# A change to a kernel

A Trainium2 kernel in Tile. Each change is traced through the code before it is run; then its result is given, and at the end why.

## The inputs

From the reference program:

~~~python
D_MODEL = 2048
BATCH = 1
SEQ = 256
DEPTH = 2
HEAD_DIM = 128
GRID_W = 64
BLOCK = 128
EPS = 1e-6
NEG_INF = -1e30
NA_HEADS = 8
NA_WIN_R = 8
NA_WIN_C = 16
GQ_HEADS = 8
GKV_HEADS = 2
ROPE_BASE = 10000.0
DIL_GROUPS = ((128, 1), (512, 4), (2048, 16))
DIL_HEADS_PER_GROUP = 4
DIL_HEADS = 12
ALIBI_MAX_EXP = 8.0
WA = NA_HEADS * HEAD_DIM
WB_Q = GQ_HEADS * HEAD_DIM
WB_KV = GKV_HEADS * HEAD_DIM
WC = DIL_HEADS * HEAD_DIM
WC_OUT = DIL_HEADS_PER_GROUP * HEAD_DIM
SPLIT_SIZES = (WA, WA, WA, WB_Q, WB_KV, WB_KV, WC, WC, WC, WA, WB_Q, WC_OUT, 3 * D_MODEL)
N_IN = WA * 4 + WB_Q * 2 + WB_KV * 2 + WC * 3 + WC_OUT + 3 * D_MODEL
kernel_name = "hybrid_gated_parallel_encoder"
_drawn_inputs = setup_inputs
def setup_inputs(seed: int = 0) -> dict:
    key = jax.random.key(seed)
    ks = jax.random.split(key, 12)
    f32 = jnp.float32
    return {
        "x": jax.random.normal(ks[0], (BATCH, SEQ, D_MODEL), f32),
        "pre_norm_g": 1.0 + 0.02 * jax.random.normal(ks[1], (DEPTH, D_MODEL), f32),
        "w_in": jax.random.normal(ks[2], (DEPTH, D_MODEL, N_IN), f32) * D_MODEL ** -0.5,
        "b_gate": 0.1 * jax.random.normal(ks[3], (DEPTH, 3 * D_MODEL), f32),
        "q_norm_g": 1.0 + 0.02 * jax.random.normal(ks[4], (DEPTH, HEAD_DIM), f32),
        "k_norm_g": 1.0 + 0.02 * jax.random.normal(ks[5], (DEPTH, HEAD_DIM), f32),
        "rpb": 0.1 * jax.random.normal(ks[6], (DEPTH, NA_HEADS, 2 * NA_WIN_R - 1, 2 * NA_WIN_C - 1), f32),
        "w_branch_a": jax.random.normal(ks[7], (DEPTH, WA, D_MODEL), f32) * WA ** -0.5,
        "w_branch_b": jax.random.normal(ks[8], (DEPTH, WB_Q, D_MODEL), f32) * WB_Q ** -0.5,
        "w_branch_c": jax.random.normal(ks[9], (DEPTH, WC_OUT, D_MODEL), f32) * WC_OUT ** -0.5,
        "w_out": jax.random.normal(ks[10], (DEPTH, D_MODEL, D_MODEL), f32) * D_MODEL ** -0.5,
        "post_norm_g": 1.0 + 0.02 * jax.random.normal(ks[11], (DEPTH, D_MODEL), f32),
    }
def setup_inputs(seed=0):
    import zlib
    import numpy as np
    out = dict(_drawn_inputs(seed))
    spreads = {}
    factors = {'q_norm_g': 8.0, 'k_norm_g': 8.0}
    for name, (base, spread) in spreads.items():
        noise = np.random.default_rng([zlib.crc32(name.encode()), seed]).standard_normal(out[name].shape)
        drawn = base * np.exp(spread * noise) if base else spread * noise
        out[name] = __import__('jax').numpy.asarray(drawn.astype(out[name].dtype))
    for name, factor in factors.items():
        out[name] = (out[name] * factor).astype(out[name].dtype)
    return out
~~~

## The kernel

This version passes the check below.

~~~python
from collections import deque
from contextlib import ExitStack
import numpy as np
import concourse.bass as bass
import concourse.tile as tile
from concourse import mybir
from concourse._compat import with_exitstack
F32 = mybir.dt.float32
FR = mybir.dt.float32r
BF16 = mybir.dt.bfloat16
I32 = mybir.dt.int32
AF = mybir.ActivationFunctionType
ALU = mybir.AluOpType
AX = mybir.AxisListType
PSUM = bass.MemoryType.PSUM
DEPTH, SEQ, DM, HD = 2, 256, 2048, 128
P = 128
GRID_W = 64
EPS = 1e-6
SCALE = HD ** -0.5
NEG = -1e30
WARM = 11
N_U = 46
LA_RAW, LA_HI, LA_LO = 6, 3, 2
LAG = 6
class Blk:
    def __init__(self, w, nk, stat, evac, pre=None):
        self.w, self.nk, self.stat, self.evac, self.pre = w, nk, stat, evac, pre
        self.nc = nk // 2
        self.lag = False
        self.far = False
        self.before = {}
        self.after = {}
    def at(self, when, key, f):
        getattr(self, when).setdefault(key, []).append(f)
@with_exitstack
def trunk(ctx, tc, x, xT, wpack, wbr_a, wbr_b, wbr_c, wout, pre_g, qk_g, bgate, post_g, abias,
          ident_d, rope_d, dist_d, x1, out):
    nc = tc.nc
    const = ctx.enter_context(tc.tile_pool(name="const", bufs=1))
    up = ctx.enter_context(tc.tile_pool(name="up", bufs=N_U))
    work = ctx.enter_context(tc.tile_pool(name="work", bufs=2))
    small = ctx.enter_context(tc.tile_pool(name="small", bufs=4))
    mm = ctx.enter_context(tc.tile_pool(name="mm", bufs=4, space=PSUM))
    aux = ctx.enter_context(tc.tile_pool(name="aux", bufs=1, space=PSUM))
    ctx.enter_context(tc.manual_schedule())
    def U(name, shape, dt=F32):
        return up.tile([P] + shape, dt, name=name, tag="u")
    def f32(ap):
        return ap.bitcast(F32)
    def pair(name, shape):
        return U(name + "h", shape, FR), U(name + "l", shape, FR)
    X = {}
    def load_x(l, nb):
        src = x if l == 0 else x1
        t = U("x", [2, 512])
        nc.sync.dma_start(out=t, in_=src[:, :, nb * 512:(nb + 1) * 512].rearrange("t p n -> p t n"))
        X[nb] = t
    gpre = const.tile([P, DEPTH * 16], F32, name="gpre")
    ident = const.tile([P, P], F32, name="ident")
    rope_c = const.tile([P, 2, 2, P], F32, name="rope_c")
    mhalf = const.tile([P, 8], F32, name="mhalf")
    nc.gpsimd.memset(mhalf, -0.5)
    nc.scalar.activation(mhalf[:, 0:1], mhalf[:, 0:1], AF.Copy)
    warm = U("warm", [2, 512], BF16)
    nc.vector.memset(warm, 0.0)
    wps = mm.tile([P, 512], F32, name="acc")
    for _ in range(WARM):
        nc.tensor.matmul(wps, lhsT=warm[:, 0, 0:P], rhs=warm[:, 1], start=True, stop=True)
    evq, light, heavy, active = deque(), deque(), deque(), []
    flow = dict(cool=0, hold=True, slot=0, split=9)
    def later(g):
        light.append((flow["slot"], g))
    def step(g):
        return next(g, "end") != "end"
    def slot():
        n = 2
        flow["slot"] += 1
        while evq and n and not flow["hold"]:
            if not step(evq[0]):
                evq.popleft()
            n -= 1
        for g in list(active):
            if not step(g):
                active.remove(g)
        if light and light[0][0] < flow["slot"]:
            g = light.popleft()[1]
            if step(g):
                active.append(g)
        elif heavy and not flow["cool"]:
            cool, g = heavy.popleft()
            flow["cool"] = cool
            if step(g):
                active.append(g)
        flow["cool"] = max(0, flow["cool"] - 1)
    def rsqrt(v, n):
        y = small.tile([P, n], F32, name="rs_y")
        nc.gpsimd.tensor_tensor(out=y, in0=v, in1=mhalf[:, :n], op=ALU.pow)
        return y
    def split(src, h, lo, scale=1.0):
        nc.scalar.activation(h, src, AF.Copy, scale=scale)
        if isinstance(scale, float) and scale == 1.0:
            nc.vector.tensor_tensor(out=lo, in0=src, in1=f32(h), op=ALU.subtract)
        else:
            nc.vector.scalar_tensor_tensor(lo, src, scale, f32(h), op0=ALU.mult, op1=ALU.subtract)
    def four_T(src):
        tp = aux.tile([P, 4, P], F32, name="tp", bufs=2)
        for j in range(4):
            nc.tensor.transpose(tp[:, j, :], src(j), ident)
        return tp
    def mm3(out_, lhs, rhs, first, last):
        (lh, ll), (rh, rl) = lhs, rhs
        nc.tensor.matmul(out_, lhsT=lh, rhs=rh, start=first, stop=False)
        nc.tensor.matmul(out_, lhsT=lh, rhs=rl, start=False, stop=False)
        nc.tensor.matmul(out_, lhsT=ll, rhs=rh, start=False, stop=last)
    stream = []
    st = dict(raw=0, hi=0, lo=0, done=-1)
    RAW, HI, LO = {}, {}, {}
    def emit_raw(i):
        b, kc = stream[i]
        if kc == 0 and b.pre:
            b.pre()
        t = U("raw", [2, 512])
        src = b.w[kc].rearrange("p (k n) -> p k n", k=2)
        if i < 2:
            for k in range(2):
                nc.sync.dma_start(out=t[:, k], in_=src[:, k])
        else:
            nc.sync.dma_start(out=t, in_=src)
        RAW[i] = t
    def emit_hi(i, ks=(slice(0, 2),)):
        HI[i] = U("wh", [2, 512], FR)
        for k in ks:
            nc.scalar.copy(HI[i][:, k], RAW[i][:, k])
    def emit_lo(i, ks=(slice(0, 2),)):
        LO[i] = U("wl", [2, 512], FR)
        for k in ks:
            nc.vector.tensor_tensor(out=LO[i][:, k], in0=RAW[i][:, k], in1=f32(HI[i][:, k]), op=ALU.subtract)
        del RAW[i]
    def ahead(i):
        n = len(stream)
        b = stream[i][0]
        la, room = (8, 13) if b.far else (0, 6)
        for key, la, room, f in (("raw", max(LA_RAW, la + 3), 99, emit_raw),
                                 ("hi", max(LA_HI, la + 1), room, emit_hi),
                                 ("lo", max(LA_LO, la), room - 1, emit_lo)):
            most = 9 if key == "raw" else flow["split"]
            while most and st[key] < min(i + 1 + la, n, st["done"] + 1 + room):
                f(st[key])
                st[key] += 1
                most -= 1
    def run_half(i, T, ps):
        b, kc = stream[i]
        wh, wl = HI[i], LO[i]
        c = slice(T * P, (T + 1) * P)
        for k in range(2):
            kt = kc * 2 + k
            h, lo, j = b.stat(kt)
            mm3(ps, (h[:, j, c], lo[:, j, c]), (wh[:, k], wl[:, k]), kt == 0, kt == b.nk - 1)
        if T == 1:
            del HI[i], LO[i]
            st["done"] = i
    prev = {}
    def layer(l):
        blocks = []
        HT, YT, MT, SZ = {}, {}, {}, {}
        S = {}
        QT, KT, V = {}, {}, {}
        before = dict(prev)
        def sq_step(nb, T):
            if "ss0" not in S:
                S["ss0"] = small.tile([P, 2, 4], F32, name="ss0", bufs=2)
            junk = work.tile([P, 512], F32, name="junk", bufs=1)
            nc.scalar.activation(junk, X[nb][:, T], AF.Square, accum_out=S["ss0"][:, T, nb:nb + 1])
        def stats():
            v = small.tile([P, 2], F32, name="v0")
            nc.vector.tensor_reduce(out=v, in_=S["ss0"], axis=AX.X, op=ALU.add)
            nc.vector.tensor_scalar(v, v, 1.0 / DM, EPS, op0=ALU.mult, op1=ALU.add)
            y = rsqrt(v, 2)
            r = small.tile([P, 4, 2], F32, name="rsx", bufs=2)
            nc.vector.tensor_copy(r[:, 0], y)
            nc.vector.tensor_scalar(r[:, 1], y, SCALE, None, op0=ALU.mult)
            nc.vector.tensor_scalar(r[:, 2], y, 0.5, None, op0=ALU.mult)
            nc.vector.scalar_tensor_tensor(r[:, 3], y, 1.0 / HD, y, op0=ALU.mult, op1=ALU.mult)
            for i, key in enumerate(("rs", "rss", "rsh", "rs2")):
                S[key] = [r[:, i, T:T + 1] for T in range(2)]
            S["rsh2"] = r[:, 2]
            flow["hold"] = False
        def gain(kt):
            return gpre[:, l * 16 + kt:l * 16 + kt + 1]
        def ht_x(nb, js):
            t = S["xT", nb]
            if nb not in HT:
                HT[nb] = pair("hT", [4, 256])
            for j in js:
                split(t[:, j], HT[nb][0][:, j], HT[nb][1][:, j], scale=gain(nb * 4 + j))
        def ht_psum(nb, T):
            if nb not in HT:
                HT[nb] = pair("hT", [4, 256])
            h, lo = HT[nb]
            tp = four_T(lambda j: X[nb][:, T, j * P:(j + 1) * P])
            c = slice(T * P, (T + 1) * P)
            t = work.tile([P, 4, P], F32, name="s", bufs=2)
            g = gpre[:, l * 16 + nb * 4:l * 16 + nb * 4 + 4]
            for j in range(4):
                nc.scalar.activation(t[:, j], tp[:, j], AF.Copy, scale=g[:, j:j + 1])
            split(t, h[:, :, c], lo[:, :, c])
        def stat_h(kt):
            h, lo = HT[kt // 4]
            return h, lo, kt % 4
        def stat_y(ub):
            def f(kt):
                h, lo = YT[ub[kt // 4]]
                return h, lo, kt % 4
            return f
        def stat_m(kt):
            h, lo = MT[kt // 4]
            return h, lo, kt % 4
        def proj(nb, evac, pre=None):
            b = Blk([wpack[l, nb, kc] for kc in range(8)], 16, stat_h, evac, pre)
            blocks.append(b)
            return b
        def tr_job(dst, tok, T, n=4):
            tp = aux.tile([P, 4, P], F32, name="tp", bufs=2)
            for j in range(n):
                nc.tensor.transpose(tp[:, j, :], tok[:, T, j * P:(j + 1) * P], ident)
            c = slice(T * P, (T + 1) * P)
            if isinstance(dst, tuple):
                split(tp[:, 0:n], dst[0][:, 0:n, c], dst[1][:, 0:n, c])
            else:
                nc.scalar.copy(dst[:, 0:n, c], tp[:, 0:n])
            yield
        def evac_qk(store, key, which, two):
            tok = {}
            def f(T, ps):
                if T == 0:
                    tok[0] = U("tok", [2, 512])
                    store[key] = pair("qk", [4, 256]) if two else U("qkT", [4, 256])
                nc.scalar.activation(tok[0][:, T], ps, AF.Copy, scale=S[which][T])
                later(tr_job(store[key], tok[0], T))
                yield
            return f
        def evac_v(key, two, then=None):
            def f(T, ps):
                if T == 0:
                    V[key] = pair("v", [2, 512]) if two else U("v", [2, 512])
                if two:
                    split(ps, V[key][0][:, T], V[key][1][:, T], scale=S["rs"][T])
                else:
                    nc.scalar.activation(V[key][:, T], ps, AF.Copy, scale=S["rs"][T])
                if then and T == 1:
                    then()
                yield
            return f
        def evac_z(key):
            tok = {}
            def f(T, ps):
                if T == 0:
                    tok[0] = U("tok", [2, 512])
                    SZ[key] = U("z", [4, 256])
                z = tok[0][:, T]
                nc.scalar.activation(z, ps, AF.Tanh, scale=S["rsh"][T])
                nc.vector.scalar_tensor_tensor(z, z, 1.0, ps, op0=ALU.add, op1=ALU.mult)
                later(tr_job(SZ[key], tok[0], T))
                yield
            return f
        def softmax(sc, p, n, w, f=None):
            nm = small.tile([P, n], F32, name="nm")
            nc.vector.tensor_reduce(out=nm, in_=sc, axis=AX.X, op=ALU.max, negate=True)
            if f is not None:
                nc.vector.tensor_tensor(out=nm, in0=nm, in1=f, op=ALU.mult)
            sm = small.tile([P, n], F32, name="sm")
            for i in range(n):
                nc.scalar.activation(p[:, i], sc[:, i], AF.Exp, bias=nm[:, i:i + 1],
                                     scale=1.0 if f is None else f[:, i:i + 1],
                                     accum_out=sm[:, i:i + 1])
            return sm
        def norm(p, sm, n, rsh):
            r = small.tile([P, n], F32, name="rsum")
            nc.vector.reciprocal(r, sm)
            nc.vector.tensor_tensor(out=r, in0=r, in1=rsh, op=ALU.mult)
            for i in range(n):
                nc.vector.tensor_scalar(p[:, i], p[:, i], r[:, i:i + 1], None, op0=ALU.mult)
        def gate(zb, hh, o, last):
            y = SZ[zb][:, hh]
            nc.vector.tensor_tensor(out=y, in0=o, in1=y, op=ALU.mult)
            if last:
                YT[zb] = pair("yT", [4, 256])
                split(SZ[zb], *YT[zb])
        def head_job(zb, hh, q, k, v, bias=None, f=None):
            sc = aux.tile([P, 2, 256], F32, name="sc")
            for T in range(2):
                c = slice(T * P, (T + 1) * P)
                mm3(sc[:, T], (q[0][:, c], q[1][:, c]), k, True, True)
            sp = U("sp", [2, 2, 256])
            s, p = sc, sp[:, 1]
            if bias is not None:
                s = sp[:, 0]
                nc.vector.tensor_tensor(out=s, in0=sc, in1=bias, op=ALU.add)
            sm = softmax(s, p, 2, 256, f=f)
            yield
            norm(p, sm, 2, S["rsh2"])
            yield
            tp = aux.tile([P, 2, 256], F32, name="tp", bufs=2)
            for T in range(2):
                for kk in range(2):
                    nc.tensor.transpose(tp[:, kk, T * P:(T + 1) * P], p[:, T, kk * P:(kk + 1) * P], ident)
            pp = U("pp", [2, 2, 256], FR)
            ph, pl = pp[:, 0], pp[:, 1]
            split(tp, ph, pl)
            yield
            o = aux.tile([P, 256], F32, name="o")
            for kk in range(2):
                mm3(o, v(kk), (ph[:, kk], pl[:, kk]), kk == 0, kk == 1)
            gate(zb, hh, o, hh == 3)
        def cols(pr, *ix):
            return pr[0][ix], pr[1][ix]
        ALL = slice(None)
        def job_a(u, hh, bias):
            q, k, v = QT["a", u], KT["a", u], V["a", u]
            d = slice(hh * P, (hh + 1) * P)
            return head_job(("a", u), hh, cols(q, ALL, hh), cols(k, ALL, hh),
                            lambda kk: cols(v, ALL, kk, d), bias=bias)
        def job_b(u, hh):
            d = slice(u * P, (u + 1) * P)
            return head_job(("b", u), hh, cols(QT["b", u], ALL, hh), cols(KT["b"], ALL, u),
                            lambda kk: cols(V["b"], ALL, kk, d), f=S["bf", u][:, hh])
        def job_c(hh, dist):
            q, k = [QT["c", g] for g in range(3)], [KT["c", g] for g in range(3)]
            v = [V["c", g] for g in range(3)]
            d = slice(hh * P, (hh + 1) * P)
            ps_ = []
            for T in range(2):
                c = slice(T * P, (T + 1) * P)
                sc = aux.tile([P, 1, 512], F32, name="sc")
                mm3(sc[:, 0, 0:256], cols(q[0], ALL, hh, c), cols(k[0], ALL, hh), True, True)
                for g in (1, 2):
                    nc.tensor.matmul(sc[:, 0, 128 + g * 128:256 + g * 128], lhsT=q[g][:, hh, c],
                                     rhs=k[g][:, hh, c], start=True, stop=True)
                sp = U("sp", [2, 1, 512])
                s, p = sp[:, 0], sp[:, 1]
                nc.vector.scalar_tensor_tensor(s[:, 0], dist[:, T], -(2.0 ** (-8.0 * (hh + 1) / 12)),
                                               sc[:, 0], op0=ALU.mult, op1=ALU.add)
                sm = softmax(s, p, 1, 512)
                ps_.append(p)
                yield
                norm(p, sm, 1, S["rsh"][T])
                if T == 0:
                    yield
            yield
            pp = U("pp", [2, 2, 256], FR)
            ph, pl = pp[:, 0], pp[:, 1]
            px = U("px", [2, 256])
            for T in range(2):
                c = slice(T * P, (T + 1) * P)
                tp = four_T(lambda j: ps_[T][:, 0, j * P:(j + 1) * P])
                split(tp[:, 0:2], ph[:, :, c], pl[:, :, c])
                nc.scalar.copy(px[:, :, c], tp[:, 2:4])
                yield
            o = aux.tile([P, 256], F32, name="o")
            for kk in range(2):
                mm3(o, cols(v[0], ALL, kk, d), (ph[:, kk], pl[:, kk]), kk == 0, False)
            for T in range(2):
                c = slice(T * P, (T + 1) * P)
                for g in (1, 2):
                    nc.tensor.matmul(o[:, c], lhsT=v[g][:, T, d], rhs=px[:, g - 1, c],
                                     start=False, stop=T == 1 and g == 2)
            gate(("c", 0), hh, o, hh == 3)
        def a_unit(u):
            bias = {}
            def pre():
                for i in range(2):
                    b = U("abias", [2, 2, 256])
                    nc.sync.dma_start(out=b, in_=abias[l, u, i].rearrange("p (h t k) -> p h t k", h=2, t=2))
                    bias[i] = b
            def go():
                for hh in range(4):
                    heavy.append((2, job_a(u, hh, bias[hh // 2][:, hh % 2])))
            proj(18 + u, evac_z(("a", u)))
            proj(0 + u, evac_qk(QT, ("a", u), "rss", True))
            proj(2 + u, evac_qk(KT, ("a", u), "rs", True))
            proj(4 + u, evac_v(("a", u), True, go), pre=pre)
        def b_tables():
            gq = U("gq", [4, P])
            nc.sync.dma_start(out=gq, in_=bass.AP(tensor=qk_g.tensor, offset=qk_g.offset + l * 4 * P,
                                                  ap=[[0, P], [P, 4], [1, P]]))
            tb = U("ropeg", [4, 2, P])
            for i in range(4):
                nc.gpsimd.tensor_tensor(out=tb[:, i], in0=rope_c[:, i % 2],
                                        in1=gq[:, i:i + 1, :].to_broadcast([P, 2, P]), op=ALU.mult)
            S["rope"] = tb
        def rope(dst, ps, T, n, which):
            tb = S["rope"]
            ct, sn = tb[:, 2 * which, T], tb[:, 2 * which + 1, T]
            nc.vector.tensor_tensor(out=dst.rearrange("p (h d) -> p h d", h=n),
                                    in0=ps.rearrange("p (h d) -> p h d", h=n),
                                    in1=ct[:, None, :].to_broadcast([P, n, P]), op=ALU.mult)
            yield
            tm = work.tile([P, 512], F32, name="s", bufs=2)[:, :n * P]
            v5 = lambda ap: ap.rearrange("p (h a s i) -> p h a s i", h=n, a=2, s=2)
            s4 = sn.rearrange("p (a s i) -> p a s i", a=2, s=2)
            for s in range(2):
                nc.vector.tensor_tensor(out=v5(tm)[:, :, :, s, :], in0=v5(ps)[:, :, :, 1 - s, :],
                                        in1=s4[:, None, :, s, :].to_broadcast([P, n, 2, 32]), op=ALU.mult)
            nc.vector.tensor_tensor(out=dst, in0=dst, in1=tm, op=ALU.add)
            yield
        def head_norm(ps, T, n):
            ss = small.tile([P, n], F32, name="hss")
            for i in range(n):
                junk = work.tile([P, 512], F32, name="junk", bufs=1)
                nc.scalar.activation(junk[:, :P], ps[:, i * P:(i + 1) * P], AF.Square,
                                     accum_out=ss[:, i:i + 1])
            nc.vector.tensor_scalar(ss, ss, S["rs2"][T], EPS, op0=ALU.mult, op1=ALU.add)
            return rsqrt(ss, n)
        def evac_qb(u):
            tok = {}
            def f(T, ps):
                if T == 0:
                    tok[0] = U("tok", [2, 512])
                    S["bf", u] = small.tile([P, 4, 2], F32, name="bf", bufs=2)
                    QT["b", u] = pair("qk", [4, 256])
                y = head_norm(ps, T, 4)
                yield from rope(tok[0][:, T], ps, T, 4, 0)
                nc.vector.tensor_scalar(S["bf", u][:, :, T], y, S["rss"][T], None, op0=ALU.mult)
                later(tr_job(QT["b", u], tok[0], T))
            return f
        def evac_kvb(T, ps):
            if T == 0:
                vb, kb = U("vb", [2, 2, 256], FR), U("kb", [2, 2, 256], FR)
                V["b"] = vb[:, 0], vb[:, 1]
                KT["b"] = kb[:, 0], kb[:, 1]
                S["kb"] = U("tok", [2, 256])
            tok = S["kb"]
            split(ps[:, 256:512], V["b"][0][:, T], V["b"][1][:, T], scale=S["rs"][T])
            y = head_norm(ps, T, 2)
            yield from rope(tok[:, T], ps[:, 0:256], T, 2, 1)
            f = small.tile([P, 2], F32, name="kf")
            nc.vector.tensor_scalar(f, y, S["rs"][T], None, op0=ALU.mult)
            for i in range(2):
                t = tok[:, T, i * P:(i + 1) * P]
                nc.scalar.activation(t, t, AF.Copy, scale=f[:, i:i + 1])
            later(tr_job(KT["b"], tok, T, n=2))
            if T == 1:
                for u in range(2):
                    for hh in range(4):
                        heavy.append((2, job_b(u, hh)))
        def go_c():
            dist = U("dist", [2, 512])
            nc.sync.dma_start(out=dist, in_=dist_d)
            for hh in range(4):
                heavy.append((4, job_c(hh, dist)))
        def merge(nb):
            G, BG = {}, {}
            def pre(i):
                def f():
                    BG[i] = work.tile([P, 512], F32, name="bg", bufs=3)
                    nc.sync.dma_start(out=BG[i], in_=bass.AP(
                        tensor=bgate.tensor, offset=bgate.offset + l * 6144 + i * 2048 + nb * 512,
                        ap=[[0, P], [1, 512]]))
                return f
            def evac_g(i):
                def f(T, ps):
                    if T == 0:
                        G[i] = U("g", [2, 512])
                    g = G[i][:, T]
                    nc.vector.scalar_tensor_tensor(g, ps, S["rs"][T], BG[i], op0=ALU.mult, op1=ALU.add)
                    nc.scalar.activation(g, g, AF.Tanh, scale=0.5)
                    yield
                return f
            def mt_job(T):
                if nb not in MT:
                    MT[nb] = pair("mT", [4, 256])
                h, lo = MT[nb]
                c = slice(T * P, (T + 1) * P)
                tp = four_T(lambda j: G[0][:, T, j * P:(j + 1) * P])
                split(tp, h[:, :, c], lo[:, :, c], scale=0.5)
                yield
            def evac_p(i):
                def f(T, ps):
                    nc.vector.scalar_tensor_tensor(G[i][:, T], G[i][:, T], 1.0, ps, op0=ALU.add, op1=ALU.mult)
                    if i:
                        nc.vector.tensor_tensor(out=G[0][:, T], in0=G[0][:, T], in1=G[i][:, T], op=ALU.add)
                    if i == 1:
                        later(mt_job(T))
                    yield
                return f
            for i in range(3):
                proj(23 + 4 * i + nb, evac_g(i), pre=pre(i))
            for i, w, nk, ub in ((0, wbr_a, 8, (("a", 0), ("a", 1))), (2, wbr_c, 4, (("c", 0),)),
                                 (1, wbr_b, 8, (("b", 0), ("b", 1)))):
                blocks.append(Blk([w[l, nb, kc] for kc in range(nk // 2)], nk, stat_y(ub), evac_p(i)))
        OG, PG, R3 = {}, {}, {}
        def x_new(nb, T):
            nc.vector.scalar_tensor_tensor(X[nb][:, T], OG[nb][:, T], R3[T], X[nb][:, T],
                                           op0=ALU.mult, op1=ALU.add)
            dst = out if l == DEPTH - 1 else x1
            nc.sync.dma_start(out=dst[T, :, nb * 512:(nb + 1) * 512], in_=X[nb][:, T])
        def out_block(nb):
            def pre():
                PG[nb] = work.tile([P, 512], F32, name="bg", bufs=3)
                nc.sync.dma_start(out=PG[nb], in_=bass.AP(
                    tensor=post_g.tensor, offset=post_g.offset + l * DM + nb * 512, ap=[[0, P], [1, 512]]))
                load_x(l, nb)
            def evac(T, ps):
                if nb == 0 and T == 0:
                    S["ss3"] = small.tile([P, 2, 4], F32, name="ss3", bufs=2)
                if T == 0:
                    OG[nb] = U("og", [2, 512])
                junk = work.tile([P, 512], F32, name="junk", bufs=1)
                nc.scalar.activation(junk, ps, AF.Square, accum_out=S["ss3"][:, T, nb:nb + 1])
                nc.vector.tensor_tensor(out=OG[nb][:, T], in0=ps, in1=PG[nb], op=ALU.mult)
                if nb == 3:
                    v = small.tile([P, 1], F32, name="v3")
                    nc.vector.tensor_reduce(out=v, in_=S["ss3"][:, T], axis=AX.X, op=ALU.add)
                    nc.vector.tensor_scalar(v, v, 1.0 / DM, EPS, op0=ALU.mult, op1=ALU.add)
                    R3[T] = rsqrt(v, 1)
                    if l == DEPTH - 1:
                        for k in range(4):
                            x_new(k, T)
                yield
            b = Blk([wout[l, nb, kc] for kc in range(8)], 16, stat_m, evac, pre)
            b.far = nb >= 2
            blocks.append(b)
            return b
        first = proj(22, evac_z(("c", 0)))
        second = None
        for g in range(3):
            b = proj(9 + g, evac_qk(QT, ("c", g), "rss", g == 0))
            second = second or b
        for g in range(3):
            proj(12 + g, evac_qk(KT, ("c", g), "rs", g == 0))
        for g in range(3):
            proj(15 + g, evac_v(("c", g), g == 0, go_c if g == 2 else None))
        a_unit(0)
        a_unit(1)
        proj(20, evac_z(("b", 0)))
        b0 = proj(21, evac_z(("b", 1)))
        b0.at("after", (0, 1), b_tables)
        proj(6, evac_qb(0))
        proj(7, evac_qb(1))
        proj(8, evac_kvb)
        for nb in range(4):
            merge(nb)
        for nb in range(4):
            lastb = out_block(nb)
        lastb.lag = True
        if l == 0:
            S["ht_x"] = ht_x
            for nb in range(1, 4):
                for k in range(2):
                    first.at("after", (2 * nb - 2 + k, 0), lambda nb=nb, k=k: ht_x(nb, (2 * k, 2 * k + 1)))
        else:
            first.lag = first.far = True
            pl = before["last"]
            xn = before["x_new"]
            for blk, key, f, nb, T in (
                    (pl, (2, 1), xn, 0, 0), (pl, (2, 1), xn, 1, 0), (pl, (3, 1), ht_psum, 0, 0),
                    (pl, (4, 1), xn, 2, 0), (pl, (4, 1), ht_psum, 1, 0), (pl, (5, 1), xn, 3, 0),
                    (pl, (5, 1), ht_psum, 2, 0), (pl, (6, 1), ht_psum, 3, 0),
                    (first, (0, 0), xn, 0, 1), (first, (0, 0), xn, 1, 1), (first, (2, 0), ht_psum, 0, 1),
                    (first, (3, 0), xn, 2, 1), (first, (3, 0), ht_psum, 1, 1), (first, (4, 0), xn, 3, 1),
                    (first, (4, 0), ht_psum, 2, 1), (first, (5, 0), ht_psum, 3, 1)):
                blk.at("after", key, lambda f=f, nb=nb, T=T: f(nb, T))
            pl.at("before", (7, 0), lambda: flow.update(split=0))
            first.at("after", (1, 0), lambda: flow.update(split=1))
            first.at("after", (6, 0), lambda: flow.update(split=9))
            first.at("before", (0, 0), lambda: flow.update(hold=True))
        for nb in range(4):
            for T in range(2):
                second.at("after", (1 + nb, T), lambda nb=nb, T=T: sq_step(nb, T))
        second.at("after", (5, 0), stats)
        prev.clear()
        prev["x_new"] = x_new
        prev["last"] = lastb
        return blocks, S
    S0 = None
    for l in range(DEPTH):
        bl, S = layer(l)
        S0 = S0 or S
        for b in bl:
            for kc in range(b.nc):
                stream.append((b, kc))
    nc.sync.dma_start(out=gpre, in_=pre_g)
    for nb in range(4):
        S0["xT", nb] = U("xT", [4, 256])
        t, src = S0["xT", nb], xT[nb].rearrange("p (k n) -> p k n", k=4)
        if nb == 0:
            nc.sync.dma_start(out=t[:, 0:2], in_=src[:, 0:2])
            emit_raw(0)
            nc.sync.dma_start(out=t[:, 2:4], in_=src[:, 2:4])
            emit_raw(1)
        else:
            nc.sync.dma_start(out=t, in_=src)
            emit_raw(2 * nb)
            if nb < 3:
                emit_raw(2 * nb + 1)
    for i in range(7, 11):
        load_x(0, i - 7)
        emit_raw(i)
    st["raw"] = 11
    nc.sync.dma_start(out=ident, in_=ident_d)
    nc.sync.dma_start(out=rope_c, in_=rope_d)
    for i in range(2):
        S0["ht_x"](0, (2 * i, 2 * i + 1))
        emit_hi(i, (0, 1))
        emit_lo(i, (0, 1))
    st["hi"] = st["lo"] = 2
    order = []
    i = 0
    while i < len(stream):
        b = stream[i][0]
        n = b.nc
        if b.lag:
            a = [(i + k, 0) for k in range(n)]
            c = [(i + k, 1) for k in range(n)]
            order += a[:LAG]
            for k in range(n - LAG):
                order += [a[LAG + k], c[k]]
            order += c[n - LAG:]
        else:
            order += [(i + k, T) for k in range(n) for T in range(2)]
        i += n
    ps = {}
    for i, T in order:
        b, kc = stream[i]
        for f in b.before.get((kc, T), ()):
            f()
        if i > 0:
            ahead(i)
        if kc == 0:
            ps[T] = mm.tile([P, 512], F32, name="acc")
        run_half(i, T, ps[T])
        for f in b.after.get((kc, T), ()):
            f()
        if kc == b.nc - 1:
            evq.append(b.evac(T, ps[T]))
        if T == 1 or b.lag:
            slot()
    while evq or active or light:
        slot()
def _tokens():
    T, s, i = np.meshgrid(np.arange(2), np.arange(2), np.arange(64), indexing="ij")
    return (4 * i + 2 * T + s).reshape(2, P)
def _shape_tables():
    tok = _tokens()
    half = HD // 4
    freqs = np.float32(10000.0) ** (-np.arange(half, dtype=np.float32) / np.float32(half))
    rope = np.zeros((P, 2, 2, 2, 2, half), np.float32)
    for a, pos in enumerate((tok // GRID_W, tok % GRID_W)):
        ang = (pos.astype(np.float32)[:, :, None] * freqs).astype(np.float32).transpose(1, 0, 2)
        for s in range(2):
            rope[:, 0, :, a, s] = np.cos(ang)
            rope[:, 1, :, a, s] = np.sin(ang) * (-1.0 if s == 0 else 1.0)
    rope = rope.reshape(P, 2, 2, P)
    dist = np.full((P, 2, 512), 1e31, np.float32)
    allt = tok.reshape(-1)
    for T in range(2):
        tq = tok[T][:, None]
        d = np.abs(tq - allt[None, :])
        dist[:, T, :256] = np.where(d <= 64, d, 1e31)
        for g, dil in ((1, 4), (2, 16)):
            tk = tok[T][None, :]
            d = np.abs(tq - tk) * 2.0 ** (-8.0 * 4 * g / 12)
            ok = (tq % dil == tk % dil) & (np.abs(tq - tk) // dil <= 64)
            dist[:, T, 128 + g * 128:256 + g * 128] = np.where(ok, d, 1e31)
    return rope, dist
def _bias_index():
    tok = _tokens()
    q = tok[:, :, None]
    k = tok.reshape(-1)[None, None, :]
    r, j, kr, c = q // GRID_W, q % GRID_W, k // GRID_W, k % GRID_W
    cs = np.clip(j - 8, 0, GRID_W - 16)
    ok = (c >= cs) & (c < cs + 16)
    idx = (kr - r + 7) * 31 + np.clip(c - j + 15, 0, 30)
    return np.where(ok, idx, 465)
def _pack(w):
    L, K, N = w.shape
    w = w.reshape(L, K // 256, 2, P, N // 512, 512)
    return np.ascontiguousarray(w.transpose(0, 4, 1, 3, 2, 5)).reshape(L, N // 512, K // 256, P, 1024)
def kernel(x, pre_norm_g, w_in, b_gate, q_norm_g, k_norm_g, rpb, w_branch_a, w_branch_b, w_branch_c,
           w_out, post_norm_g):
    import concourse.bacc as bacc
    from concourse.bass_utils import run_bass_kernel_spmd
    A = lambda a: np.asarray(a)
    tok = _tokens()
    flat = tok.reshape(-1)
    rope, dist = _shape_tables()
    swap = np.arange(P).reshape(2, 2, 32)[:, ::-1].reshape(P)
    qg, kg = A(q_norm_g), A(k_norm_g)
    table = np.concatenate([A(rpb).reshape(DEPTH, 8, 465), np.full((DEPTH, 8, 1), NEG, np.float32)], axis=2)
    ab = table[:, :, _bias_index()].reshape(DEPTH, 2, 2, 2, 2, P, 256).transpose(0, 1, 2, 5, 3, 4, 6)
    arrays = {
        "x": A(x)[0][flat].reshape(2, P, DM),
        "xT": A(x)[0][flat].T.reshape(4, 4, P, SEQ).transpose(0, 2, 1, 3).reshape(4, P, 1024),
        "wpack": _pack(A(w_in)),
        "wa": _pack(A(w_branch_a)),
        "wb": _pack(A(w_branch_b)),
        "wc": _pack(A(w_branch_c)),
        "wo": _pack(A(w_out)),
        "pre_g": A(pre_norm_g).reshape(DEPTH * 16, P).T,
        "qk_g": np.stack([qg, qg[:, swap], kg, kg[:, swap]], axis=1),
        "bgate": A(b_gate),
        "post_g": A(post_norm_g),
        "abias": ab.reshape(DEPTH, 2, 2, P, 1024),
        "ident": np.eye(P, dtype=np.float32),
        "rope": rope,
        "dist": dist,
    }
    nc = bacc.Bacc("TRN2", target_bir_lowering=False, num_devices=1)
    feed, args = {}, []
    for name, a in arrays.items():
        a = np.ascontiguousarray(a)
        feed[f"in_{name}_dram"] = a
        args.append(nc.dram_tensor(f"in_{name}_dram", a.shape, mybir.dt.from_np(a.dtype), kind="ExternalInput").ap())
    args.append(nc.dram_tensor("x1_dram", (2, P, DM), F32, kind="Internal").ap())
    args.append(nc.dram_tensor("out_0_dram", (2, P, DM), F32, kind="ExternalOutput").ap())
    with tile.TileContext(nc) as tc:
        trunk(tc, *args)
    r = run_bass_kernel_spmd(nc, [feed], core_ids=[0])
    o = r.results[0]["out_0_dram"].reshape(SEQ, DM)
    res = np.empty((1, SEQ, DM), np.float32)
    res[0, flat] = o
    return res
~~~

## The check

Each version is built for the chip and then run in the instruction-level simulator with its race detector on. The run must end, and the outputs must be finite and agree with the reference within bounds. A version can fail by a data race, a semaphore race, a deadlock, NaN or inf, wrong values, a read of memory that it has not written, or a refusal by the build. The simulator fills memory that was never written with NaN and refuses most reads of bytes that still belong to an earlier tile. Tile gives a tile its slot at its first write; tiles of one tag take their slots in the order in which the code first writes them, while other ready work may be reordered; a deadlock over slots is found when the kernel is built.

## Change 1, to the kernel above

~~~diff
--- before.py
+++ after.py
@@ -69,8 +69,8 @@
         nc.tensor.matmul(wps, lhsT=warm[:, 0, 0:P], rhs=warm[:, 1], start=True, stop=True)
     evq, light, heavy, active = deque(), deque(), deque(), []
     flow = dict(cool=0, hold=True, slot=0, split=9)
-    def later(g):
-        light.append((flow["slot"], g))
+    def later(g, wait=0):
+        light.append((flow["slot"] + wait, g))
     def step(g):
         return next(g, "end") != "end"
     def slot():
@@ -301,6 +301,7 @@
             yield
             norm(p, sm, 2, S["rsh2"])
             yield
+            yield
             tp = aux.tile([P, 2, 256], F32, name="tp", bufs=2)
             for T in range(2):
                 for kk in range(2):
@@ -439,7 +440,7 @@
             for i in range(2):
                 t = tok[:, T, i * P:(i + 1) * P]
                 nc.scalar.activation(t, t, AF.Copy, scale=f[:, i:i + 1])
-            later(tr_job(KT["b"], tok, T, n=2))
+            later(tr_job(KT["b"], tok, T, n=2), 1)
             if T == 1:
                 for u in range(2):
                     for hh in range(4):
@@ -508,12 +509,17 @@
                     OG[nb] = U("og", [2, 512])
                 junk = work.tile([P, 512], F32, name="junk", bufs=1)
                 nc.scalar.activation(junk, ps, AF.Square, accum_out=S["ss3"][:, T, nb:nb + 1])
+                if nb == 2:
+                    v = small.tile([P, 1], F32, name="v3", bufs=2)
+                    nc.vector.tensor_reduce(out=v, in_=S["ss3"][:, T, 0:3], axis=AX.X, op=ALU.add)
+                    nc.vector.tensor_scalar(v, v, 1.0 / DM, EPS, op0=ALU.mult, op1=ALU.add)
+                    S["v3", T] = v
+                if nb == 3:
+                    v = S["v3", T]
+                    nc.vector.scalar_tensor_tensor(v, S["ss3"][:, T, 3:4], 1.0 / DM, v, op0=ALU.mult, op1=ALU.add)
+                    R3[T] = rsqrt(v, 1)
                 nc.vector.tensor_tensor(out=OG[nb][:, T], in0=ps, in1=PG[nb], op=ALU.mult)
                 if nb == 3:
-                    v = small.tile([P, 1], F32, name="v3")
-                    nc.vector.tensor_reduce(out=v, in_=S["ss3"][:, T], axis=AX.X, op=ALU.add)
-                    nc.vector.tensor_scalar(v, v, 1.0 / DM, EPS, op0=ALU.mult, op1=ALU.add)
-                    R3[T] = rsqrt(v, 1)
                     if l == DEPTH - 1:
                         for k in range(4):
                             x_new(k, T)
~~~

### Trace

1. The diff, in order.
 - `later(g, wait=0)` stamps a queued light job with `flow["slot"] + wait`. It touches only the Python queue `light`.
 - `head_job` gains a second `yield` between `norm` and the `tp` transposes. This affects the lifetime of `sp` (tag "u") and when `tp`, `pp` and `o` are issued.
 - `evac_kvb` queues its transpose with `wait` 1, so the job that writes `KT["b"]` (tile `kb`, tag "u") moves.
 - In `out_block`, a partial sum `v3` of shape [P, 1], `bufs=2`, is formed at `nb == 2` and kept in `S["v3", T]`. At `nb == 3` it is finished with one `scalar_tensor_tensor`, and `R3[T]` comes before the `OG` multiply.

2. The gate for light jobs is `if light and light[0][0] < flow["slot"]`, followed by `elif heavy and not flow["cool"]`. With stamp `s`, a job can run at slot `s+1`; with `wait` 1, at `s+2`. The `elif` lets a heavy job run whenever the light head is not yet ready. Does any heavy job rely on a light job queued before it?

3. `job_b` does. It passes `cols(KT["b"], ALL, u)` to `head_job`, whose first step issues `mm3(sc[:, T], ..., k, True, True)`. The only writer of `KT["b"]` is `tr_job`, through `split(tp[:, 0:n], dst[0][:, 0:n, c], dst[1][:, 0:n, c])`. In `evac_kvb`, `U("kb", [2, 2, 256], FR)` only makes the tile. The `split` there writes `V["b"]`, which is the other tile, `vb`. So both halves of `kb` come solely from the two light jobs.

4. Queue state when kvb ends in layer 0. Slots are numbered by stream item, since `slot()` runs once per item at T == 1 in these blocks.
 - The blocks of 8 items are: z c (0–7), q c (8–31), k c (32–55), v c (56–79), unit a0 (80–111), unit a1 (112–143), z b (144–159), qb (160–175), kvb (176–183).
 - `stats` runs at item 13 and clears `hold`, so evacuations have caught up long before item 79.
 - A one-yield evacuator takes two steps, so one is drained per slot.
 - `go_c` therefore runs at slot 80. The C jobs pop at 80 and 84, then at 90 and 94, because light jobs take 88 and 89.
 - `go` for a0 runs at slot 112, with pops at 112, 114, 116 and 118. For a1 it runs at 144, with pops at 144, 146, 148 and 150.
 - Nothing else is appended to `heavy` before kvb. At slot 183 `heavy` is empty and `cool` is 0.
 - The light jobs of qb1 were popped at 177 and 178, so `light` is empty too.

5. kvb by hand. Its generator has two yields inside `rope`, so it takes three steps, and two steps are taken per slot.
 - Slot 183: T=0 steps 1 and 2.
 - Slot 184: T=0 step 3, which queues `tr_job` for T=0, then T=1 step 1.
 - Slot 185: T=1 steps 2 and 3, which queue `tr_job` for T=1 and append the eight B jobs to `heavy`.

6. With the old stamps, T=0 carries 184. At slot 185 the test 184 < 185 is true, so the T=0 transpose pops and `heavy` is skipped. At slot 186 the T=1 stamp, 185, is less than 186 and it pops. `job_b(0, 0)` first runs at slot 187, after both halves are written. The old order rests on this exact priority.

7. With the new stamps, T=0 carries 185 and T=1 carries 186. At slot 184 `heavy` is still empty. At slot 185 the test is 185 < 185, which is false. The `elif` then sees eight B jobs and `cool` 0, so `job_b(0, 0)` pops and takes its first step at once. `QT["b", 0]` was filled around slots 169–170, but neither `tr_job` of kvb has been stepped. `mm3` is written into the program with `kb[:, 0, 0]` and `kb[:, 1, 0]` as moving operands, over all 256 columns. No write to `kb` precedes it.

8. Can Tile repair the order? Its dependencies follow the order of accesses in the code. The read comes first here, so the later `split` into `kb` becomes a write after that read rather than a producer for it. `kb` has no first write before this access, hence no slot filled with its data. The bytes are either never written or an earlier "u" tile's. The failure is one of reading, and it does not depend on timing.

9. Could some earlier delay leave `cool` nonzero at 185? The last heavy pop is at 150, and `flow["cool"] = max(0, flow["cool"] - 1)` has run more than thirty times since. No.

10. The extra `yield`: jobs start two slots apart, and each now transposes three slots after its start. `active` is stepped oldest first. `nm`, `sm` and `rsum` have four buffers and are consumed within the first two steps. The last B job would finish around slot 205, before the `wbr_b` block of `merge(0)` at item 214, so `YT["b", 1]` exists in time. Whether the longer life of `sp` strains the 46 "u" slots is not totalled here.

11. The `v3` hunk: `S["ss3"][:, T, 0:3]` has been written by `accum_out` for nb 0, 1 and 2 before the reduce. EPS is added once, and column 3 is scaled by 1/DM and added to `v`, giving the same mean up to rounding. Two live tiles, T=0 and T=1, fit `bufs=2`. The operands are fp32 in SBUF on VectorE, and `rsqrt` is unchanged on GpSimd. `S` is per layer, so the names do not cross layers. Harmless.

12. Weighing: the one certain fault is the kvb delay. It lets the first B head's score matmuls be issued ahead of both transposes that fill `kb`. It occurs in layer 0 on every schedule. The forecast is a read of memory that was never written or still belongs to another tile, possibly noticed as early as tracing or building.

Verdict before the run: it reads memory that it has not written, or goes out of bounds (chance of passing: 3 in 100).

### Result

The version read memory that it had not written, or went out of bounds.

~~~text
RuntimeError: Attempt to read data for sbuf tensor kb_4528 (id: 777) accessed memory that's potentially conflicting with
  - wl_4459 (line 48, id: 766)
~~~

## Trying a fix

Step 7 found it: `kb_4528` is the `kb` tile that `job_b(0, 0)` reads at slot 185, and `wl_4459` an earlier "u" tile still owning those bytes. A repair must run the B jobs behind both transposes; appending them from the second transpose's job does so and keeps the added wait.

~~~diff
--- before.py
+++ after.py
@@ -441,9 +441,11 @@
                 t = tok[:, T, i * P:(i + 1) * P]
                 nc.scalar.activation(t, t, AF.Copy, scale=f[:, i:i + 1])
-            later(tr_job(KT["b"], tok, T, n=2), 1)
-            if T == 1:
-                for u in range(2):
-                    for hh in range(4):
-                        heavy.append((2, job_b(u, hh)))
+            def kb_job():
+                yield from tr_job(KT["b"], tok, T, n=2)
+                if T == 1:
+                    for u in range(2):
+                        for hh in range(4):
+                            heavy.append((2, job_b(u, hh)))
+            later(kb_job(), 1)
         def go_c():
             dist = U("dist", [2, 512])
~~~

The transposes pop at slots 186 and 187; the second job resumes at 188 and only then fills `heavy`, so both halves of `kb` are written before any B score. Pops run 188 to 202 and the last gate falls at 206, before item 216 reads `YT["b", 1]`. The longer life of `sp` remains a risk: a rough count of live "u" tiles in the B phase gives about 40 of 46. Chance of passing: 88 in 100.

The patched version passed the check.

The run confirms that `kb` is filled before the first B score and that the longer life of `sp` builds without a deadlock; the patched version was not run on a chip. The patch cures the fault: only the second transpose's job, on its resumption at slot 188, fills `heavy` with B jobs. Nothing of the change is given up, and slot 187 is taken by that transpose anyway. The hunks were not tested one by one.

## Why change 1 failed

The deciding rule is Tile's: dependencies follow the order of accesses in the code, so a read written first does not wait for a later write. Before the change no explicit order protected these lines, only the light queue's priority in `slot()`: a ready transpose shut out the `elif` in each of the two slots before the first B job.

A chip would likely give wrong values too (not run): TensorE would multiply by whatever those bytes hold, such as weight data, since nothing makes the matmul wait for the later write.

The trace in hindsight. The forecast was right. Steps 7 and 8 decided it, and the message shows the second of step 8's two cases: the bytes were still an earlier "u" tile's. Recounted: kvb is items 176–183, the `wbr_b` block starts at item 214, and the old stamps give 185, 186 and 187, as stated. Step 10 left the strain on the 46 "u" slots untotalled; the patched version keeps the extra `yield` and the `v3` lines, which settles that doubt for the simulator and bears out step 11.

To carry over. When a queued producer job is given a later start, check whether a consumer in another queue was held back only by that producer being ready first, and run the slot numbers for the first consumer.
